# A change to a kernel

A Trainium2 kernel in raw Bass. Each change is traced through the code before it is run; then its result is given, and at the end why.

## The inputs

From the reference program:

~~~python
D_MODEL = 1024
BATCH = 1
SEQ = 256
DEPTH = 1
CHUNK = 64
D_MIX = D_MODEL
GM_GROUPS = 8
GM_GROUP_DIM = 64
GM_WIDTH = GM_GROUPS * GM_GROUP_DIM
GM_BLOCK = 128
DN_HEADS = 4
DN_HEAD_DIM = 128
DN_WIDTH = DN_HEADS * DN_HEAD_DIM
DN_CONV = 4
D_IN = 2 * GM_WIDTH + 4 * DN_WIDTH + 2 * DN_HEADS
D_FF = 2816
EPS = 1e-6
DEPTH_2 = 2
HEAD_DIM = 64
FOX_HEADS = 8
FOX_WIDTH = FOX_HEADS * HEAD_DIM
POOL_GROUPS = 4
POOL_WINDOWS = (2, 4, 8, 16)
POOL_WIDTH = D_MODEL - FOX_WIDTH
POOL_GROUP_DIM = POOL_WIDTH // POOL_GROUPS
Q_BLOCK = 128
IN_COLS = 4 * FOX_WIDTH + FOX_HEADS + POOL_WIDTH
SPLITS = (FOX_WIDTH, 2 * FOX_WIDTH, 3 * FOX_WIDTH, 4 * FOX_WIDTH, 4 * FOX_WIDTH + FOX_HEADS)
RWKV_HEADS = D_MODEL // HEAD_DIM
DECAY_LORA = 64
AAA_LORA = 64
MV_LORA = 32
GATE_LORA = 160
D_FF_2 = -(-(8 * D_MODEL) // (3 * 256)) * 256
RMS_EPS = 1e-6
GN_EPS = 64e-5
N_EVEN = (DEPTH_2 + 1) // 2
N_ODD = DEPTH_2 // 2
_drawn_inputs = setup_inputs
def setup_inputs(seed=0):
    out = dict(first_inputs(seed))
    for name, value in second_inputs(seed + 1).items():
        if name != "x":
            out[name + "_2"] = value
    return out
def setup_inputs(seed=0):
    import zlib
    import numpy as np
    out = dict(_drawn_inputs(seed))
    spreads = {}
    factors = {'gm_ln_b': 6.432,
     'hy_q_gain_2': 4.054,
     'hy_k_gain_2': 4.273,
     'rw_k_k_2': 6.054,
     'rw_ln_b_2': 6.831}
    for name, (base, spread) in spreads.items():
        noise = np.random.default_rng([zlib.crc32(name.encode()), seed]).standard_normal(out[name].shape)
        drawn = base * np.exp(spread * noise) if base else spread * noise
        out[name] = __import__('jax').numpy.asarray(drawn.astype(out[name].dtype))
    for name, factor in factors.items():
        out[name] = (out[name] * factor).astype(out[name].dtype)
    return out
~~~

## The kernel

This version passes the check below. Parts that the changes do not touch are left out, as marked.

~~~python
import itertools
from contextlib import ExitStack
import numpy as np
import concourse.bass as bass
from concourse import mybir
P = 128
TOK = 256
TT = TOK // P
D = 1024
KT = D // P
FF = 2816
GROUPS = FF // 256
CHUNK_COLS = 2048
RAW = 3
SPLIT = 3
# ... lines 16 to 20 left out
AX_X = mybir.AxisListType.X
# ... lines 22 to 45 left out
STAGES = [("ffn", 0), ("mix1", 0), ("ffn", 1), ("rms", 0), ("fox", 0), ("ffn", 2), ("rwkv", 0), ("ffn", 3)]
# ... lines 47 to 98 left out
    cols, at = [], {}
    n = 0
    for name, m in parts.items():
        at[name] = n
# ... lines 103 to 123 left out
VEC_AT = {}
# ... lines 125 to 141 left out
def build(nc, stream, consts, vectors, x_in, rows, kept_x, out):
    names = stream_plan(STAGES)
    CH = {name: c for c, name in enumerate(names)}
    NCH = len(names)
    PLAIN = {c for name, c in CH.items() if name[0] in ("w_in", "rw") or name in (("lora", 0, 0), ("lora", 0, 1))}
    used_after = {("lora", 0, 2): CH[("rw", 0, 11)] + 0.5, **{("w_out", 0, j): CH[("w_in", 0, 1)] + 0.1 * (j + 1) for j in range(3)}}
    use_order = sorted(range(NCH), key=lambda c: used_after.get(names[c], c))
    USE = {c: place for place, c in enumerate(use_order)}
    SLOT = {c: c % SPLIT for c in range(NCH)}
    for j in range(3):
        SLOT[CH[("w_out", 0, j)]] = (CH[("w_out", 0, 3)] + j) % SPLIT
    LOWS = list(itertools.accumulate(int(c not in PLAIN) for c in range(NCH)))
    ctx = ExitStack()
    with ctx:
        def sb(name, shape, dt=F32):
            return ctx.enter_context(nc.sbuf_tensor(name, shape, dt))
        def sem(name):
            return ctx.enter_context(nc.semaphore(name))
        raw = sb("raw", [P, RAW, CHUNK_COLS])
        whi = sb("whi", [P, SPLIT, CHUNK_COLS], F32R)
        wlo = sb("wlo", [P, SPLIT, CHUNK_COLS], F32R)
# ... lines 163 to 169 left out
        MORE_AT = H_AT + 2 * KT * TOK
        ARENA = MORE_AT + 3072
        with ExitStack() as below:
            f_both = below.enter_context(nc.sbuf_tensor("f_both", [P, 2, KT, TOK], F32R))
            f_hi, f_lo = f_both[:, 0, :, :], f_both[:, 1, :, :]
            below.enter_context(nc.sbuf_tensor("between", [P, H_AT - 2 * KT * TOK], F32))
            hhi = below.enter_context(nc.sbuf_tensor("hhi", [P, KT, TOK], F32R))
            hlo = below.enter_context(nc.sbuf_tensor("hlo", [P, KT, TOK], F32R))
        arena = sb("arena", [P, ARENA])
        psum = ctx.enter_context(nc.psum_tensor("psum", [P, 8, 512], F32))
        def const(name, n=P):
            return con[:, CONST_AT[name]:CONST_AT[name] + n]
        def area(at, *shape):
            n = int(np.prod(shape))
            assert at + n <= ARENA, (at, shape)
            v = arena[:, at:at + n]
            if len(shape) == 2:
                v = v.rearrange("p (a b) -> p a b", a=shape[0])
            if len(shape) == 3:
                v = v.rearrange("p (a b c) -> p a b c", a=shape[0], b=shape[1])
            return v
# ... lines 191 to 200 left out
        def s(name):
            if name not in S:
                S[name] = sem(name)
            return S[name]
# ... lines 205 to 209 left out
        x_ready = S["x_ready"]
        high_made, low_made, chunk_used = S["high_made"], S["low_made"], S["chunk_used"]
# ... lines 212 to 223 left out
        def high(eng, c, i=None):
# ... lines 225 to 233 left out
        x_base = {}
# ... lines 235 to 247 left out
        def three_passes(out, w_hi, w_lo, h_hi, h_lo, weights_stand, start, stop, skip=False):
            if weights_stand:
                nc.tensor.matmul(out, w_hi, h_hi, start=start, stop=False, skip_group_check=skip)
                nc.tensor.matmul(out, w_hi, h_lo, start=False, stop=False, skip_group_check=skip)
                return nc.tensor.matmul(out, w_lo, h_hi, start=False, stop=stop, skip_group_check=skip)
            nc.tensor.matmul(out, h_hi, w_hi, start=start, stop=False, skip_group_check=skip)
            nc.tensor.matmul(out, h_hi, w_lo, start=False, stop=False, skip_group_check=skip)
            return nc.tensor.matmul(out, h_lo, w_hi, start=False, stop=stop, skip_group_check=skip)
# ... lines 256 to 271 left out
        def columns_out(slot, bank, hi=hhi, lo=hlo, halves=(0, 1), wait=None):
# ... lines 273 to 280 left out
        def idle_constants(count, bank):
            for _ in range(count):
                nc.tensor.matmul(psum[:, bank, 0:256], const("ident"), con[:, 0:256], start=True, stop=True)
        def tokens_out(slot, bank, hi=hhi, lo=hlo, n=256, halves=(0, 1), order=range(KT), wait=None, between=None):
            for m in halves:
                for k in order:
                    if wait and m == 0:
                        wait(k)
                    if between:
                        between(m, k)
                    w = (slice(None), slot, slice(k * 256, k * 256 + n))
                    t = (slice(None), k, slice(m * P, m * P + P))
                    mm = three_passes(psum[:, bank, m * 256:m * 256 + n], whi[w], wlo[w], hi[t], lo[t],
                                      False, k == order[0], k == order[-1])
            return mm
# ... lines 296 to 310 left out
        for st_, n_ in norm_of.items():
            scale_at[n_ + 1] = scale_at[n_] + {"fox": 7, "rwkv": 3}.get(st_[0], 4)
            root_at[n_ + 1] = root_at[n_] + (2 if st_[0] == "fox" else 1)
        NORMS = ["ffn1_norm", "mix_norm", "ffn2_norm", "mix_norm_2a", "ffn_norm_2a", "mix_norm_2b", "ffn_norm_2b"]
# ... lines 315 to 347 left out
        def halves_scalar(eng, n, stage, gain, h=hhi, amid=None):
# ... lines 349 to 426 left out
                ins = nc.vector.tensor_scalar(diagonal[:, m, :], const("ident"), stat[:, 4 + m:5 + m], None, ALU.mult)
# ... lines 428 to 446 left out
                mm = nc.tensor.transpose(psum[:, k // 2, at:at + P], x[:, m, k * P:(k + 1) * P], const("ident"))
# ... lines 448 to 470 left out
        def right_half(eng, c, g, which, i=None, f=0):
# ... lines 472 to 569 left out
                ins = nc.vector.tensor_scalar(diagonal[:, m, :], const("ident"), stat[:, 4 + m:5 + m], None, ALU.mult)
# ... lines 571 to 579 left out
        def turn_piece(eng, n, stage, j):
            if stage:
                eng.wait_ge(x_ready, 4 * (stage - 1) + j + 1)
            else:
                eng.wait_ge(S["x_loaded"], 16)
            for k in (2 * j, 2 * j + 1):
                for m in range(TT):
                    at = (k % 2) * 256 + m * P
                    mm = nc.tensor.transpose(psum[:, TURN_BANK[j], at:at + P], x[:, m, k * P:(k + 1) * P], const("ident"))
            mm.then_inc(S["turned"], 1)
# ... lines 590 to 714 left out
        def ffn_vector(eng, f, n, next_lows=None):
# ... lines 716 to 766 left out
        def bank2(b):
            return psum[:, b, :].rearrange("p (a n) -> p a n", a=2)
        bank_read = {6: s("bank_read6"), 7: s("bank_read7")}
        PROJ = {}
# ... lines 771 to 773 left out
        def proj_bank(name):
            return 6 + PROJ[name] % 2
        def plain_loaded(eng, c):
            eng.wait_ge(raw_loaded[c % RAW], 16 * (c // RAW + 1))
        def plain_columns(slot, bank, h, wait=None, parts=range(4)):
# ... lines 779 to 786 left out
        def plain_tokens(slot, bank, h, wait=None, n=256, parts=range(4), between=None):
# ... lines 788 to 823 left out
        def out_tensor(eng, kind, ready, order, n, stage):
            for j in range(4):
                c = CH[(kind, 0, j)]
                eng.wait_ge(low_made, LOWS[c])
                if j < 2:
                    eng.wait_ge(bank_read[6 + j], sum(1 for n_, q_ in PROJ.items() if USE[CH[n_]] < USE[c] and q_ % 2 == j))
                else:
                    eng.wait_ge(x_ready, x_base[kind] + j - 1)
                wait = (lambda k: eng.wait_ge(ready, order[k])) if j == 0 else None
                tokens_out(SLOT[c], 6 + j % 2, order=list(order), wait=wait).then_inc(chunk_used, 1)
                if j:
                    turn_piece(eng, n, stage, j - 1)
        h_first = area(H_AT, KT, TOK)
        hs = area(MORE_AT, KT, TOK)
# ... lines 838 to 877 left out
        W_IN = lambda j: ("w_in", 0, j)
        half_rows = lambda c: slice((c % 2) * 64, (c % 2) * 64 + 64)
        INVERSE_BANK = (0, 3)
        MIXED_BANK = (5, 0)
# ... lines 882 to 943 left out
            def gate(j):
                projected(eng, W_IN(j))
                zc = zg[:, :, (j - 10) * 256:(j - 10) * 256 + 256]
                read(nc.scalar.activation(zc, bank2(proj_bank(W_IN(j))), ACT.Silu), W_IN(j))
# ... lines 948 to 975 left out
        def mix1_vector(eng, st):
# ... lines 977 to 998 left out
            def first_conv():
                eng.wait_ge(bank_read[6], 1)
                for k in (3, 2, 1, 0):
                    for t in (4, 5):
                        if k == 3:
                            ins = nc.vector.tensor_scalar(qkv[:, t, :], cin[:, t - 4, 3:259], tap(3, t), None, ALU.mult)
                        else:
                            ins = nc.vector.scalar_tensor_tensor(out=qkv[:, t, :], in0=cin[:, t - 4, k:k + 256], scalar=tap(k, t),
# ... lines 1007 to 1010 left out
            def conv(j):
                projected(eng, W_IN(j))
                src = bank2(proj_bank(W_IN(j)))
                for back in range(4):
                    for i in range(2):
                        t = QKV[j] + i
                        if back == 0:
                            ins = nc.vector.tensor_scalar(qkv[:, t, :], src[:, i, :], tap(3, t), None, ALU.mult)
                        else:
                            ins = nc.vector.scalar_tensor_tensor(out=qkv[:, t, back:TOK], in0=src[:, i, 0:TOK - back],
# ... lines 1021 to 1064 left out
            def level(n_):
                for g in range(2):
                    eng.wait_ge(s("m1_tsum"), 2 * n_ + g + 1)
                    e, sums = slice(4 * g, 4 * g + 4), bank8(INVERSE_BANK[g])[:, 0:4, :]
                    if n_ == len(LEVELS) - 1:
                        nc.vector.tensor_tensor(TTm[:, e, :], TTm[:, e, :], sums, ALU.add).then_inc(s("m1_tnew"), 1)
                    else:
                        nc.vector.tensor_tensor(Tm[:, e, :], Tm[:, e, :], sums, ALU.add).then_inc(s("m1_tnew"), 1)
                        eng.wait_ge(s("m1_tnew"), 2 * n_ + g + 1)
                        nc.vector.transpose(flat(TTm, g), flat(Tm, g)).then_inc(s("m1_tturned"), 1)
# ... lines 1075 to 1133 left out
            for m in range(2):
                ins = nc.vector.tensor_scalar(va[:, m, :], va[:, m, :], mv[:, 2 * m:2 * m + 1], lnr[:, 2 + m:3 + m],
                                              ALU.subtract, ALU.mult)
            steps(ins)
            for k, op in enumerate((ALU.mult, ALU.add)):
                ins = nc.vector.tensor_tensor(va, va, lnp[:, k:k + 1, :].broadcast_to((P, 2, 512)), op)
# ... lines 1140 to 1157 left out
            for m in range(2):
                eng.wait_ge(s("m1_mixed"), m + 1)
                ins = nc.vector.tensor_tensor(osq[:, m, :].rearrange("p (a n) -> p a n", a=4), bank4(MIXED_BANK[m]), gbias, ALU.add)
            steps(ins)
            def gated(j):
                name = W_IN(j)
                eng.wait_ge(bank_read[proj_bank(name)], PROJ[name] // 2 + 1)
                ys = yraw[:, 2 * j:2 * j + 2, :].rearrange("p a (m n) -> p a m n", m=2)
                by = osq.rearrange("p m (a n) -> p a m n", a=4)[:, 2 * j:2 * j + 2, :, :]
                nc.vector.tensor_tensor(ys, ys, by, ALU.mult).then_inc(s("m1_gated"), 1)
# ... lines 1168 to 1179 left out
        def mix1_tensor(eng, st):
# ... lines 1181 to 1187 left out
                    mm = nc.tensor.transpose(bank4(4 + b)[:, g, :], ws[:, 4 * b + g, :], const("ident"))
# ... lines 1189 to 1225 left out
            def turned(t0, m):
                for h in range(4):
                    mm = nc.tensor.transpose(bank4((2, 5)[m])[:, h, :], qkv[:, t0 + h, m * P:(m + 1) * P], const("ident"))
                mm.then_inc(s("m1_kvturned"), 1)
# ... lines 1230 to 1376 left out
        U = area(10240, 4, 272)
# ... lines 1378 to 1395 left out
        def fox_scalar(eng, highs, st):
# ... lines 1397 to 1400 left out
            N = lambda j: ("hy_w_in", 0, j)
# ... lines 1402 to 1412 left out
            for at, eps in ((eps_q, 64 * EPS), (eps_k, EPS)):
                ins = nc.scalar.activation(stat[:, at:at + 2], stat[:, 50:52], ACT.Square, scale=float(np.sqrt(eps)))
            steps(ins)
            def root(j):
                eng.wait_ge(s("m2_sums"), j + 1)
                for m in range(2):
                    part, eps = slice(8 * j + 4 * m, 8 * j + 4 * m + 4), (eps_q if j < 2 else eps_k) + m
                    nc.scalar.activation(qk_root[:, part], qk_sq[:, part], ACT.Sqrt, scale=1.0 if j < 2 else 1.0 / 64,
                                         bias=stat[:, eps:eps + 1]).then_inc(s("m2_root"), 1)
            def values(j):
                projected(eng, N(j))
                for m in range(2):
                    ins = nc.scalar.activation(fv[:, m, (j - 4) * 256:(j - 4) * 256 + 256], bank2(proj_bank(N(j)))[:, m, :],
                                               ACT.Copy, scale=stat[:, 4 + m:5 + m])
                read(ins, N(j))
            def exps(u):
# ... lines 1429 to 1433 left out
                for k, h in enumerate(heads):
                    nc.scalar.activation(FP[:, u % 2, k * keys:(k + 1) * keys], FL[:, u % 2, k * keys:(k + 1) * keys], ACT.Exp,
                                         scale=-1.0, bias=fneg[:, 4 * u + k:4 * u + k + 1], accum_out=fsum[:, 8 * m + h:8 * m + h + 1])\
# ... lines 1437 to 1461 left out
            for b in range(2):
                eng.wait_ge(s("m2_turned"), b + 1)
                nc.scalar.activation(fqk[:, 2 * b:2 * b + 2, :], bank2(b), ACT.Copy,
                                     scale=vec[:, VEC_AT["q_gain"]:VEC_AT["q_gain"] + 1]).then_inc(s("m2_unit"), 1)
# ... lines 1466 to 1485 left out
            for j in (6, 7):
                projected(eng, N(j))
                for m in range(2):
                    ins = nc.scalar.activation(fog[:, m, (j - 6) * 256:(j - 6) * 256 + 256], bank2(proj_bank(N(j)))[:, m, :],
# ... lines 1490 to 1492 left out
            for b in range(2):
                eng.wait_ge(s("m2_pooled"), b + 1)
                for g in (2 * b, 2 * b + 1):
                    nc.scalar.activation(hhi[:, 4 + g, :], bank2(b)[:, g % 2, :], ACT.Copy,
                                         scale=vec[:, VEC_AT["pool_scale"] + g:VEC_AT["pool_scale"] + g + 1])\
# ... lines 1498 to 1501 left out
        def fox_vector(eng, st):
            halves_vector(eng, norm_of[st], STAGES.index(st), VEC_AT["fox_gain"], R_fox)
            steps = Steps(eng, "dve_step")
            N = lambda j: ("hy_w_in", 0, j)
# ... lines 1506 to 1539 left out
            for t in (U, WA, WB):
                ins = nc.vector.memset(t[:, :, 0:16], 0.0)
            steps(ins)
            def pool_sums():
                for j in (9, 10):
                    eng.wait_ge(bank_read[proj_bank(N(j))], PROJ[N(j)] // 2 + 1)
                src = U
                for g0, dst in enumerate((WA, WB, WA, WB)):
# ... lines 1548 to 1550 left out
                    src = dst
# ... lines 1552 to 1579 left out
            for m in range(2):
                eng.wait_ge(s("m2_pv"), 2 if m == 0 else 6)
                steps(nc.vector.reciprocal(frec[:, 8 * m:8 * m + 8], fsum[:, 8 * m:8 * m + 8]))
                y3 = yo[:, m, :].rearrange("p (h d) -> p h d", h=8)
# ... lines 1584 to 1601 left out
        def fox_tensor(eng, st):
            N = lambda j: ("hy_w_in", 0, j)
# ... lines 1604 to 1648 left out
                nc.tensor.matmul(psum[:, 4, 8 * m:8 * m + 8], f_n[:, m * P:m * P + P], const("ident", 8)[0:8, :], start=True, stop=False)
                mm = nc.tensor.matmul(psum[:, 4, 8 * m:8 * m + 8], f_l[:, m * P:m * P + P], const("ident", 8)[0:8, :],
                                      start=False, stop=True)
# ... lines 1652 to 1685 left out
                    mm = nc.tensor.transpose(bank4(2 + u % 2)[:, k, :], FP[:, u % 2, k * P:(k + 1) * P], const("ident"))
# ... lines 1687 to 1747 left out
        vt = area(10240, 2, D)
        roots = area(10240, 8, 256)
        shifted = area(12288, 8, 256)
        variant_x = [area(H_AT + KT * TOK * i, KT, TOK) for i in range(2)]
# ... lines 1752 to 1754 left out
        bk = [area(at, 2, D) for at in (6144, 14336)]
# ... lines 1756 to 1762 left out
        LT_level = [area(20480 + 512 * q, 8, 64) for q in range(2)]
        R_all, U_all = (area(at, 2, 8, 64) for at in (4096, 5120))
        Z, Z_decayed = area(21504, 8, 64), area(22016, 8, 64)
# ... lines 1766 to 1774 stand in the diff
        lw = area(20488, 3, 256)
        V_AT = lambda name, k: vec[:, VEC_AT[name] + k:VEC_AT[name] + k + 1]
        VARIANTS = (1, 4, 5, 2, 0, 3)
# ... lines 1778 to 1792 stand in the diff
            if v < 3:
                eng.wait_ge(s("rw_first"), v + 1)
            else:
                eng.wait_ge(chunk_used, USE[CH[RW(FIRST_OF[v] + 3)]] + 1)
        def counted(eng, name, k, chunk):
            if k < 4:
                eng.wait_ge(s(name), 2 * k)
            else:
                eng.wait_ge(s(name), 7)
                eng.wait_ge(chunk_used, chunk + 1)
        head_rows = lambda h: slice(64 * h, 64 * h + 64)
        sum_bank = lambda c, h: 6 + (h + c) % 2
        def rwkv_scalar(eng, highs, st):
            n, stage = norm_of[st], STAGES.index(st)
# ... lines 1807 to 1809 left out
            for b in range(4):
                eng.wait_ge(S["turned"], 4 * n + b + 1)
                for k in (2 * b, 2 * b + 1):
                    nc.scalar.activation(ht[:, k, 1:257], psum[:, b, (k % 2) * 256:(k % 2) * 256 + 256], ACT.Copy,
                                         scale=V_AT(NORMS[n], k)).then_inc(S["h_high"], 1)
            eng.wait_ge(s("rw_first"), 2)
            nc.scalar.activation(lw[0:64, 0, :], psum[0:64, 0, 0:256], ACT.Tanh).then_inc(s("rw_lw"), 1)
            nc.scalar.activation(lw[64:128, 0, :], psum[64:128, 0, 256:512], ACT.Copy).then_inc(s("rw_lw"), 1)
# ... lines 1818 to 1821 left out
            nc.scalar.activation(gm_hi, lw[:, 1, :], ACT.Copy).then_inc(S["rw_lw"], 1)
            nc.scalar.activation(gt_hi[0:32], lw[0:32, 2, :], ACT.Copy).then_inc(S["rw_lw"], 1)
            for k in range(8):
# ... lines 1825 to 1827 left out
                nc.scalar.activation(sw[:, k, :], bank2(2 + b)[:, k % 2, :], ACT.Sigmoid, bias=V_AT("w0", k)).then_inc(s("rw_sig"), 1)
                nc.scalar.activation(aa[:, k, :], bank2(4 + b)[:, k % 2, :], ACT.Sigmoid, bias=V_AT("a0", k)).then_inc(s("rw_sig"), 1)
            def root(b):
                eng.wait_ge(s("rw_sums"), b + 1)
                nc.scalar.activation(roots[:, 2 * b:2 * b + 2, :], bank2(b), ACT.Sqrt).then_inc(s("rw_root"), 1)
            for j in range(4):
# ... lines 1834 to 1842 left out
                nc.scalar.activation(roots[:, 2 * j:2 * j + 2, :], kk[:, 2 * j:2 * j + 2, :], ACT.Square).then_inc(s("rw_sq"), 1)
# ... lines 1844 to 1854 left out
            nc.scalar.activation(sw, sums, ACT.Exp, scale=DECAY).then_inc(s("rw_exp"), 1)
            eng.wait_ge(s("rw_exp"), 2)
            nc.scalar.activation(sums, sums, ACT.Exp, scale=-DECAY).then_inc(s("rw_exp"), 1)
# ... lines 1858 to 1862 left out
            def copy_bk(m, b):
                eng.wait_ge(s("rw_bkturned"), 4 * m + b + 1)
                nc.scalar.activation(bk[m][:, b // 2, (b % 2) * 512:(b % 2) * 512 + 512], psum[:, 2 + b, :], ACT.Copy)\
                    .then_inc(s("rw_bk"), 1)
            def copy_x(m, n):
                for q in range(2):
                    eng.wait_ge(s("rw_xsum"), at_level(m, n, q) + 1)
                    nc.scalar.activation(X_half[q], bank8(q), ACT.Copy).then_inc(s("rw_x"), 1)
            def copy_r(c):
                r = slice((c % 2) * 64, (c % 2) * 64 + 64)
                for h in range(2):
                    eng.wait_ge(s("rw_state_sum"), state_summed[c][h])
                    nc.scalar.activation(R_all[r, h, :, :].rearrange("p t d -> p (t d)"), psum[head_rows(h), sum_bank(c, h), :], ACT.Copy)\
                        .then_inc(s("rw_r"), 1)
            def copy_u(c):
                r = slice((c % 2) * 64, (c % 2) * 64 + 64)
                for h in range(2):
                    eng.wait_ge(s("rw_usum"), 2 * c + h + 1)
                    nc.scalar.activation(U_all[r, h, :, :].rearrange("p t d -> p (t d)"), psum[head_rows(h), 4 + h, :], ACT.Copy)\
# ... lines 1882 to 1909 stand in the diff
                if n_ >= 3:
                    for b in range(4):
                        copy_bk(n_ - 3, b)
            copy_r(0)
            eng.wait_ge(s("x_kept"), 16)
            for n_ in range(len(LEVELS)):
# ... lines 1916 to 1922 left out
                if n_ == 3:
                    copy_u(1)
                if n_ == 4:
# ... lines 1926 to 1952 stand in the diff
            scaled_rows(eng, n)
            steps(nc.vector.memset(ht[:, :, 0:1], 0.0))
            def mix_tile(v, k):
                mu = VEC_AT["mu"] + 8 * VARIANTS[v] + k
                nc.vector.scalar_tensor_tensor(out=variant_x[v % 2][:, k, :], in0=shifted[:, k, :], scalar=vec[:, mu:mu + 1],
                                               in1=ht[:, k, 1:257], op0=ALU.mult, op1=ALU.add).then_inc(s("rw_mixed"), 1)
            for b in range(4):
                eng.wait_ge(S["h_high"], 8 * n + 2 * b + 2)
                for k in (2 * b, 2 * b + 1):
                    nc.vector.tensor_tensor(shifted[:, k, :], ht[:, k, 0:256], ht[:, k, 1:257], ALU.subtract)\
# ... lines 1963 to 1974 left out
            nc.vector.tensor_tensor(gm_lo, lw[:, 1, :], gm_hi.bitcast(F32), ALU.subtract).then_inc(s("rw_lwlo"), 1)
            nc.vector.tensor_tensor(gt_lo[0:32], lw[0:32, 2, :], gt_hi[0:32].bitcast(F32), ALU.subtract).then_inc(S["rw_lwlo"], 1)
            mix_variant(4)
            eng.wait_ge(s("rw_sig"), 16)
            for k in range(8):
                ins = nc.vector.tensor_tensor_scan(sums[:, k, :], const("restart", TOK), sw[:, k, :], 0.0, ALU.mult, ALU.add)
            steps(ins)
            nc.vector.tensor_tensor(sw, sums, sw, ALU.subtract).then_inc(s("rw_before"), 1)
            for k in range(8):
                ins = nc.vector.tensor_scalar(rr[:, k, :], aa[:, k, :], 1.0, V_AT("k_a", k), ALU.subtract, ALU.mult)
# ... lines 1985 to 1991 left out
            for j in range(4):
                name = RW(4 + j)
                eng.wait_ge(bank_read[proj_bank(name)], PROJ[name] // 2 + 1)
                for k in (2 * j, 2 * j + 1):
                    nc.vector.tensor_scalar(kk[:, k, :], kx[:, k, :], V_AT("k_k", k), None, ALU.mult).then_inc(s("rw_kk"), 1)
                eng.wait_ge(s("rw_kk"), 2 * j + 2)
                k = slice(2 * j, 2 * j + 2)
                nc.vector.scalar_tensor_tensor(out=kx[:, k, :], in0=rr[:, k, :], scalar=1.0, in1=kx[:, k, :],
                                               op0=ALU.add, op1=ALU.mult).then_inc(s("rw_kx"), 1)
# ... lines 2001 to 2008 left out
            for j in range(0, 4):
                eng.wait_ge(bank_read[proj_bank(RW(j))], PROJ[RW(j)] // 2 + 1)
            eng.wait_ge(s("rw_kx"), 4)
            eng.wait_ge(s("rw_mixed"), 48)
            for k in range(8):
                nc.vector.scalar_tensor_tensor(out=rk[:, k, :], in0=rr[:, k, :], scalar=V_AT("r_k", k), in1=kx[:, k, :],
                                               op0=ALU.mult, op1=ALU.mult).then_inc(s("rw_rk"), 1)
            eng.wait_ge(s("rw_exp"), 2)
            steps(nc.vector.tensor_tensor(aa, aa, sw, ALU.mult))
            eng.wait_ge(s("rw_rk"), 8)
            steps(nc.vector.tensor_tensor(kx, kx, sw, ALU.mult))
# ... lines 2020 to 2027 stand in the diff
                eng.wait_ge(s("rw_scores"), 4 * m + 2 * i_ + q + 1)
                for h in range(2):
                    nc.vector.tensor_tensor(into[:, 4 * h:4 * h + 4, :], bank4(2 + 2 * q + h), four(const("half_before_upto")),
                                            ALU.mult).then_inc(s("rw_masked"), 1)
            def start_turned(m, q):
                eng.wait_ge(s("rw_masked"), 8 * m + 2 * q + 2)
                steps(nc.vector.tensor_tensor(TTr_half[m][q], LR[m][q][:, :, 0:64], over8("half1"), ALU.mult))
                steps(nc.vector.tensor_tensor(TTr_half[m][q], over8("half_ident"), TTr_half[m][q], ALU.add))
# ... lines 2036 to 2045 left out
            def level_half(m, n, q):
                eng.wait_ge(s("rw_tsum"), at_level(m, n, q) + 1)
                if n == len(LEVELS) - 1:
                    nc.vector.tensor_tensor(TTr_half[m][q], TTr_half[m][q], bank8(q), ALU.add).then_inc(s("rw_tnew"), 1)
                else:
                    nc.vector.tensor_tensor(T_half[q], T_half[q], bank8(q), ALU.add).then_inc(s("rw_tnew"), 1)
                    eng.wait_ge(s("rw_tnew"), at_level(m, n, q) + 1)
                    nc.vector.transpose(TTr_half[m][q].rearrange("p e n -> p (e n)"),
                                        T_half[q].rearrange("p e n -> p (e n)")).then_inc(s("rw_tturned"), 1)
            def level(m, n):
                for q in range(2):
                    level_half(m, n, q)
            def next_state(c):
                eng.wait_ge(s("rw_zsum"), c + 1)
                if c:
                    eng.wait_ge(s("rw_zdecayed"), c)
                    nc.vector.tensor_tensor(Z, Z_decayed, bank8(2), ALU.add).then_inc(s("rw_z"), 1)
                else:
# ... lines 2064 to 2084 stand in the diff
            first_start(0)
            masked_scores(0, 0, 0)
            first_start(1)
            level_half(0, 0, 0)
            masked_scores(0, 0, 1)
            level_half(0, 0, 1)
# ... lines 2091 to 2099 stand in the diff
                        masked_scores(1, n_ - 1, q)
            for q in range(2):
                start(1, q)
            for n_ in range(len(LEVELS)):
                if n_ == 1:
# ... lines 2105 to 2147 stand in the diff
            n = norm_of[st]
            idle_constants(6, 3)
            norm_tensor(eng, n)
            idle_constants(1, 7)
            def first(v, bank, half, c, at, width, stride):
                plain_loaded(eng, c)
                for k in range(KT):
                    eng.wait_ge(s("rw_mixed"), 8 * v + k + 1)
                    mm = nc.tensor.matmul(psum[0:width, bank, half * 256:half * 256 + 256],
                                          raw[:, c % RAW, at + k * stride:at + k * stride + width], variant_x[v % 2][:, k, :],
                                          start=k == 0, stop=k == KT - 1)
# ... lines 2159 to 2161 left out
            first(2, 1, 0, L0, P, P, 256).then_inc(chunk_used, 1)
            first(2, 1, 1, L1, D, 32, 32).then_inc(s("rw_first"), 1)
# ... lines 2164 to 2173 left out
            mm.then_inc(chunk_used, 1)
# ... lines 2175 to 2180 left out
            for j in range(4):
                project(eng, RW(4 + j), plain_columns, h=variant_x[1], wait=made(3) if j == 0 else None)
# ... lines 2183 to 2200 left out
            def scores(m, i_, q):
# ... lines 2202 to 2204 left out
                src = (aa, kx)[i_]
# ... lines 2206 to 2221 left out
                        mm = nc.tensor.transpose(bank4(2 + b)[:, k, :], bkT[m][i_][:, at:at + P], const("ident"))
# ... lines 2223 to 2295 left out
            def state_from_values(c):
# ... lines 2297 to 2301 left out
                if c == 2:
                    eng.wait_ge(s("rw_bk"), 8)
# ... lines 2304 to 2308 left out
            def state_from_u(c):
                m, r = c // 2, slice((c % 2) * 64, (c % 2) * 64 + 64)
                eng.wait_ge(s("rw_ub"), 2 * c + 2)
# ... lines 2312 to 2317 left out
            def y_early(c):
# ... lines 2319 to 2321 left out
                if c:
                    for t in range(8):
                        for h in (1 - c % 2, c % 2):
                            d = slice(64 * h, 64 * h + 64)
                            mm = nc.tensor.matmul(bank8(sum_bank(c, h))[d, t, :], rr[d, t, tok], Z[d, t, :], start=t == 0, stop=False,
# ... lines 2327 to 2330 left out
                for i, (t, h) in enumerate(same[:2] + [th for pair in zip(other[:6], same[2:]) for th in pair] + other[6:]):
# ... lines 2332 to 2334 left out
                    nc.tensor.matmul(bank8(sum_bank(c, h))[head_rows(h), t, :], AK[m][t // 4][r, 4 * h + t % 4, 64:128],
                                     vt[r, m, col:col + 64], start=c == 0 and t == 0, stop=False, skip_group_check=True)
            def y_late(c):
                m, r = c // 2, slice((c % 2) * 64, (c % 2) * 64 + 64)
                eng.wait_ge(s("rw_ub"), 2 * c + 2)
                for t in range(8):
                    for h in range(2):
# ... lines 2342 to 2348 stand in the diff
                scores(0, 0, q)
            level_x(0, 0, (0,))
            scores(0, 1, 0)
            level_t(0, 0, (0,))
            level_x(0, 0, (1,))
            level_t(0, 0, (1,))
            scores(0, 1, 1)
            for n_ in range(1, len(LEVELS)):
# ... lines 2357 to 2361 left out
                level_t(0, n_)
                if n_ < 3:
                    scores(1, n_ - 1, 1)
# ... lines 2365 to 2372 stand in the diff
                if n_ == 0:
                    u_solve(0)
                if n_ == 1:
# ... lines 2376 to 2390 left out
                    state_from_values(1)
                    u_from_values(2)
                if n_ == 3:
# ... lines 2394 to 2406 stand in the diff
            eng.wait_ge(s("rw_lwlo"), 2)
# ... lines 2408 to 2413 stand in the diff
            u_from_values(3)
            u_from_state(3)
# ... lines 2416 to 2443 stand in the diff
                over8 = const(f"half{LEVELS[n]}", 64).rearrange("p (a n) -> p a n", a=1).broadcast_to((P, 8, 64))
                for q in range(2):
# ... lines 2446 to 2449 left out
            def to_tokens(m, i_):
                pcb = pc[:, :, 2 * m:2 * m + 2].rearrange("p k (c a) -> p k c a", a=1).broadcast_to((P, 8, 2, 64))
                nc.gpsimd.tensor_tensor(bkT[m][i_].rearrange("p (k c t) -> p k c t", k=8, c=2),
                                        (aa, kx)[i_][:, :, m * P:(m + 1) * P].rearrange("p k (c t) -> p k c t", c=2), pcb, ALU.mult)\
                    .then_inc(s("rw_bkT"), 1)
            def decayed(c):
                eng.wait_ge(s("rw_z"), c)
                nc.gpsimd.tensor_tensor(Z_decayed, Z, pc[:, :, c:c + 1].broadcast_to((P, 8, 64)), ALU.mult)\
# ... lines 2458 to 2471 left out
        def _(sp):
# ... lines 2473 to 2480 left out
            def load(c):
                if c - RAW in PLAIN:
                    sp.wait_ge(chunk_used, USE[c - RAW] + 1)
# ... lines 2484 to 2608 left out
~~~

## The check

Each version is built for the chip and then run in the instruction-level simulator with its race detector on. The run must end, and the outputs must be finite and agree with the reference within bounds. A version can fail by a data race, a semaphore race, a deadlock, NaN or inf, wrong values, a read of memory that it has not written, or a refusal by the build. The simulator fills memory that was never written with NaN and refuses most reads of bytes that still belong to an earlier tile.

## Change 1, to the kernel above

~~~diff
--- before.py
+++ after.py
@@ -1766,9 +1766,12 @@
         s3m = area(22528, 512)
         pc = s3m[:, 0:32].rearrange("p (k c) -> p k c", k=8)
         bonus = s3m[:, 32:64]
-        gsum, gmean, gvar, groot, gscale = (s3m[:, 64 + 32 * k:96 + 32 * k] for k in range(5))
+        vsum, vbonus, gvar, groot, gscale = (s3m[:, 64 + 32 * k:96 + 32 * k] for k in range(5))
         Y = x
         yt = area(0, 8, 256)
+        gate_copy = area(6144, 8, 256)
+        bv = area(8192, 2, D)
+        bv_gated = area(16384, 8, 256)
         ysq = area(12288, 2, D)
         gm_hi, gm_lo = ahi[:, 1, 0, :], alo[:, 1, 0, :]
         gt_hi, gt_lo = ahi[:, 1, 1, :], alo[:, 1, 1, :]
@@ -1778,15 +1781,12 @@
         FIRST_OF = {3: 4, 4: 0, 5: 8}
         RW = lambda j: ("rw", 0, j)
         L0, L1, L2 = (CH.get(("lora", 0, j)) for j in range(3))
-        TURNED = [(4, 5), (6, 7), (0, 1), (4, 5)]
+        GATE_BANK, BONUS_BANK, TURNED = (0, 1, 2, 1), (3, 0, 3, 0), (4, 5, 2, 3)
+        LATE_SUMS = {at_: i_ + 1 for i_, at_ in enumerate((("y", 0), ("y", 1), ("g", 0), ("y", 2), ("g", 1), ("y", 3), ("g", 2)))}
         PASSES = [(m, q) for m in range(2) for q in range(2)]
         values_summed = {1: 3, 2: 6, 3: 11}
         state_summed = {0: (1, 2), 1: (4, 5), 2: (8, 9), 3: (12, 13)}
         y_state_summed = {1: 7, 2: 10, 3: 14}
-        def first_of_piece(w):
-            return w + 1 if w < 2 else 2 * w + 1
-        def second_of_piece(w):
-            return w + 3 if w < 2 else 2 * w + 2
         def at_level(m, n, q):
             return 10 * m + 2 * n + q
         def variant_used(eng, v):
@@ -1882,28 +1882,36 @@
                         .then_inc(s("rw_ub"), 1)
             def copy_y(c):
                 m, r = c // 2, slice((c % 2) * 64, (c % 2) * 64 + 64)
-                eng.wait_ge(s("rw_ysum"), c + 1)
+                eng.wait_ge(s("rw_late_sum"), LATE_SUMS[("y", c)])
                 for h in range(2):
                     nc.scalar.activation(Y[r, m, :].rearrange("p (t h d) -> p t h d", t=8, h=2)[:, :, h, :],
                                          psum[head_rows(h), sum_bank(c, h), :].rearrange("p (t d) -> p t d", t=8), ACT.Copy)\
                         .then_inc(s("rw_y"), 1)
             def squares(w):
                 m, q = PASSES[w]
-                eng.wait_ge(s("rw_moments"), first_of_piece(w))
+                eng.wait_ge(s("rw_y"), 4 * m + 4)
                 cols = slice(q * 512, q * 512 + 512)
                 nc.scalar.activation(ysq[:, m, cols], Y[:, m, cols], ACT.Square).then_inc(s("rw_roots"), 1)
+            def late_squares(c):
+                r = slice((c % 2) * 64, (c % 2) * 64 + 64)
+                eng.wait_ge(s("rw_late_sum"), LATE_SUMS[("y", c)])
+                for h in range(2):
+                    nc.scalar.activation(ysq[r, 1, :].rearrange("p (t h d) -> p t h d", t=8, h=2)[:, :, h, :],
+                                         psum[head_rows(h), sum_bank(c, h), :].rearrange("p (t d) -> p t d", t=8), ACT.Square)\
+                        .then_inc(s("rw_roots"), 1)
             def deviation(w):
-                eng.wait_ge(s("rw_moments"), second_of_piece(w))
+                eng.wait_ge(s("rw_moments"), w + 1)
                 hs = slice(8 * w, 8 * w + 8)
                 nc.scalar.activation(groot[:, hs], gvar[:, hs], ACT.Sqrt, scale=1.0 / 64, bias=stat[:, 59:60])\
                     .then_inc(s("rw_roots"), 1)
-            def normed_turned(b):
-                eng.wait_ge(s("rw_out"), b + 1)
-                for k in (2 * b, 2 * b + 1):
-                    nc.scalar.activation(yt[:, k, :], bank2(TURNED[b][0])[:, k % 2, :], ACT.Identity, scale=V_AT("ln_w", k),
-                                         bias=V_AT("ln_b", k)).then_inc(s("rw_yt"), 1)
+            def gate(b):
+                if b < 3:
+                    eng.wait_ge(s("rw_late_sum"), LATE_SUMS[("g", b)])
+                else:
+                    eng.wait_ge(chunk_used, USE[L2] + 1)
+                nc.scalar.activation(gate_copy[:, 2 * b:2 * b + 2, :], bank2(GATE_BANK[b]), ACT.Copy).then_inc(s("rw_gate"), 1)
             def y_high(b):
-                eng.wait_ge(s("rw_gated"), b + 1)
+                eng.wait_ge(s("rw_gated"), b + 5)
                 nc.scalar.activation(hhi[:, 2 * b:2 * b + 2, :], yt[:, 2 * b:2 * b + 2, :], ACT.Copy).then_inc(s("rw_yhi"), 1)
             for n_ in range(len(LEVELS)):
                 copy_x(0, n_)
@@ -1926,27 +1934,27 @@
                     copy_y(1)
             copy_r(2)
             copy_u(2)
-            for piece in range(2):
-                squares(piece)
+            gate(0)
+            squares(0)
+            squares(1)
             copy_y(2)
             copy_r(3)
-            for piece in range(2):
-                deviation(piece)
+            late_squares(2)
+            deviation(0)
+            deviation(1)
             copy_u(3)
+            gate(1)
+            late_squares(3)
             copy_y(3)
-            squares(2)
             deviation(2)
-            normed_turned(0)
-            squares(3)
+            gate(2)
             deviation(3)
-            normed_turned(1)
+            gate(3)
             y_high(0)
-            normed_turned(2)
-            y_high(1)
-            normed_turned(3)
+            eng.wait_ge(s("rw_out"), 8)
             eng.dma_start(x[:, :, :].rearrange("p m d -> p (m d)"), kept_x).then_inc(s("x_back"), 16)
-            y_high(2)
-            y_high(3)
+            for b in range(1, 4):
+                y_high(b)
         def rwkv_vector(eng, st):
             n = norm_of[st]
             steps = Steps(eng, "dve_step")
@@ -2020,8 +2028,22 @@
             eng.wait_ge(s("rw_exp"), 3)
             steps(nc.vector.tensor_tensor(rr, rr, sums, ALU.mult))
             nc.vector.tensor_copy(pc, sums.rearrange("p k (c t) -> p k c t", c=4)[:, :, :, 63]).then_inc(s("rw_scaled"), 1)
+            heads_of = lambda v, j: v.rearrange("p (m j h) -> p m j h", m=2, j=4)[:, :, j, :]
+            values_of = lambda j: vt[:, :, j * 256:(j + 1) * 256].rearrange("p m (h d) -> p m h d", h=4)
+            def value_sums(j):
+                eng.wait_ge(bank_read[proj_bank(RW(8 + j))], PROJ[RW(8 + j)] // 2 + 1)
+                steps(nc.vector.tensor_reduce(heads_of(vsum, j), values_of(j), AX_X, ALU.add))
+            def centre_values(j):
+                means = heads_of(vsum, j).rearrange("p m (h a) -> p m h a", a=1).broadcast_to((P, 2, 4, 64))
+                nc.vector.scalar_tensor_tensor(out=values_of(j), in0=means, scalar=-1.0 / 64, in1=values_of(j),
+                                               op0=ALU.mult, op1=ALU.add).then_inc(s("rw_scaled"), 1)
+            for j in range(2):
+                value_sums(j)
+                centre_values(j)
             eng.wait_ge(s("rw_bonus_sum"), 1)
             nc.vector.tensor_copy(bonus, psum[:, 4, 0:32]).then_inc(s("rw_scaled"), 1)
+            value_sums(2)
+            centre_values(2)
             over8 = lambda name: const(name, 64).rearrange("p (a n) -> p a n", a=1).broadcast_to((P, 8, 64))
             def masked_scores(m, i_, q):
                 into = (LR, AK)[i_][m][q]
@@ -2064,21 +2086,19 @@
                     nc.vector.tensor_copy(Z, bank8(2)).then_inc(s("rw_z"), 1)
             over64 = lambda v: v.rearrange("p (h a) -> p h a", a=1).broadcast_to((P, 8, 64))
             piece = lambda t, w: t[:, PASSES[w][0], PASSES[w][1] * 512:PASSES[w][1] * 512 + 512].rearrange("p (h d) -> p h d", h=8)
-            def centre(w):
-                eng.wait_ge(s("rw_y"), 4 * PASSES[w][0] + 4)
-                y3, hs = piece(Y, w), slice(8 * w, 8 * w + 8)
-                steps(nc.vector.tensor_reduce(gsum[:, hs], y3, AX_X, ALU.add))
-                steps(nc.vector.tensor_scalar(gmean[:, hs], gsum[:, hs], 1.0 / 64, None, ALU.mult))
-                nc.vector.tensor_tensor(y3, y3, over64(gmean[:, hs]), ALU.subtract).then_inc(s("rw_moments"), 1)
-            def bonus_v(w):
-                eng.wait_ge(s("rw_ysum"), 2 * PASSES[w][0] + 2)
-                v3 = piece(vt, w)
-                nc.vector.tensor_tensor(v3, v3, over64(bonus[:, 8 * w:8 * w + 8]), ALU.mult).then_inc(s("rw_yn"), 1)
+            def bonus_scaled(w):
+                if w == 0:
+                    eng.wait_ge(s("rw_bkT"), 4)
+                    eng.wait_ge(s("rw_scaled"), 6)
+                    steps(nc.vector.scalar_tensor_tensor(out=vbonus, in0=vsum, scalar=1.0 / 64, in1=bonus, op0=ALU.mult, op1=ALU.mult))
+                steps(nc.vector.tensor_tensor(piece(bv, w), piece(vt, w), over64(bonus[:, 8 * w:8 * w + 8]), ALU.mult))
+            def bonus_whole(w):
+                nc.vector.tensor_tensor(piece(bv, w), piece(bv, w), over64(vbonus[:, 8 * w:8 * w + 8]), ALU.add).then_inc(s("rw_yn"), 1)
             def variance(w):
-                eng.wait_ge(s("rw_roots"), first_of_piece(w))
+                eng.wait_ge(s("rw_roots"), (1, 2, 8, 8)[w])
                 nc.vector.tensor_reduce(gvar[:, 8 * w:8 * w + 8], piece(ysq, w), AX_X, ALU.add).then_inc(s("rw_moments"), 1)
             def normed(w):
-                eng.wait_ge(s("rw_roots"), second_of_piece(w))
+                eng.wait_ge(s("rw_roots"), (5, 6, 9, 10)[w])
                 y3, hs = piece(Y, w), slice(8 * w, 8 * w + 8)
                 steps(nc.vector.reciprocal(gscale[:, hs], groot[:, hs]))
                 nc.vector.tensor_tensor(y3, y3, over64(gscale[:, hs]), ALU.mult).then_inc(s("rw_yn"), 1)
@@ -2091,9 +2111,12 @@
             masked_scores(0, 1, 0)
             masked_scores(0, 1, 1)
             for n_ in range(1, len(LEVELS)):
+                if n_ == 3:
+                    value_sums(3)
                 if n_ == 4:
                     for q in range(2):
                         start_turned(1, q)
+                    centre_values(3)
                 level(0, n_)
                 if n_ < 3:
                     for q in range(2):
@@ -2105,43 +2128,55 @@
                     next_state(0)
                 if n_ == 4:
                     next_state(1)
-                level(1, n_)
-            for w in range(2):
-                centre(w)
-            next_state(2)
-            for w in range(2):
-                variance(w)
-            for w in range(2):
-                bonus_v(w)
-            for w in range(2):
-                normed(w)
-            for w in range(2, 3):
-                centre(w)
-                variance(w)
-                bonus_v(w)
-                normed(w)
-            bonus_v(3)
-            def gated(b):
+                level_half(1, n_, 0)
+                if n_ < 4:
+                    bonus_scaled(n_)
+                level_half(1, n_, 1)
+                if n_ < 4:
+                    bonus_whole(n_)
+            def gated_bonus(b):
+                if b == 0:
+                    eng.wait_ge(s("rw_late_sum"), LATE_SUMS[("y", 1)])
+                eng.wait_ge(s("rw_out"), b + 1)
+                eng.wait_ge(s("rw_gate"), b + 1)
+                for k in (2 * b, 2 * b + 1):
+                    ins = nc.vector.scalar_tensor_tensor(out=bv_gated[:, k, :], in0=bank2(BONUS_BANK[b])[:, k % 2, :],
+                                                         scalar=V_AT("ln_b", k), in1=gate_copy[:, k, :], op0=ALU.add, op1=ALU.mult)
+                ins.then_inc(s("rw_gated"), 1)
+            def gated_y(b):
+                eng.wait_ge(s("rw_out"), b + 5)
+                for k in (2 * b, 2 * b + 1):
+                    ins = nc.vector.scalar_tensor_tensor(out=yt[:, k, :], in0=bank2(TURNED[b])[:, k % 2, :], scalar=V_AT("ln_w", k),
+                                                         in1=gate_copy[:, k, :], op0=ALU.mult, op1=ALU.mult)
+                steps(ins)
+            def whole(b):
                 k = slice(2 * b, 2 * b + 2)
-                eng.wait_ge(s("rw_yt"), 2 * b + 2)
-                eng.wait_ge(chunk_used, USE[L2] + 1)
-                steps(nc.vector.tensor_tensor(yt[:, k, :], yt[:, k, :], bank2(TURNED[b][1]), ALU.add))
-                nc.vector.tensor_tensor(yt[:, k, :], yt[:, k, :], bank2(b), ALU.mult).then_inc(s("rw_gated"), 1)
+                eng.wait_ge(s("rw_gated"), b + 1)
+                nc.vector.tensor_tensor(yt[:, k, :], yt[:, k, :], bv_gated[:, k, :], ALU.add).then_inc(s("rw_gated"), 1)
             def y_low(b):
                 k = slice(2 * b, 2 * b + 2)
                 eng.wait_ge(s("rw_yhi"), b + 1)
                 nc.vector.tensor_tensor(hlo[:, k, :], yt[:, k, :], hhi[:, k, :].bitcast(F32), ALU.subtract)\
                     .then_inc(s("rw_ylo"), 1)
-            centre(3)
-            gated(0)
-            variance(3)
-            normed(3)
-            gated(1)
-            y_low(0)
-            gated(2)
-            y_low(1)
-            gated(3)
-            y_low(2)
+            next_state(2)
+            variance(0)
+            variance(1)
+            gated_bonus(0)
+            normed(0)
+            normed(1)
+            gated_bonus(1)
+            for w in (2, 3):
+                variance(w)
+            for w in (2, 3):
+                normed(w)
+            gated_bonus(2)
+            gated_y(0)
+            gated_bonus(3)
+            whole(0)
+            for b in range(1, 4):
+                gated_y(b)
+                y_low(b - 1)
+                whole(b)
             y_low(3)
             eng.wait_ge(s("x_back"), 16)
         def rwkv_tensor(eng, st):
@@ -2342,7 +2377,7 @@
                         q, e = t // 4, 4 * h + t % 4
                         mm = nc.tensor.matmul(bank8(sum_bank(c, h))[head_rows(h), t, :], LR[m][q][r, e, 64:128], U_all[r, h, t, :], start=False,
                                               stop=True, skip_group_check=True)
-                mm.then_inc(s("rw_ysum"), 1)
+                mm.then_inc(s("rw_late_sum"), 1)
             eng.wait_ge(s("rw_root"), 4)
             eng.wait_ge(s("rw_scaled"), 2)
             for q in range(2):
@@ -2365,8 +2400,7 @@
                 else:
                     turn(n_ - 3, 1)
                 if n_ == 3:
-                    for j in (10, 11):
-                        eng.wait_ge(bank_read[proj_bank(RW(j))], PROJ[RW(j)] // 2 + 1)
+                    eng.wait_ge(s("rw_scaled"), 6)
                     u_from_values(0)
             for n_ in range(len(LEVELS)):
                 level_x(1, n_)
@@ -2394,13 +2428,19 @@
                     y_early(1)
             def gates(b):
                 for k in range(2):
-                    o = bank2(b)[:, k, :]
+                    o = bank2(GATE_BANK[b])[:, k, :]
                     at = (2 * b + k) * P
                     w = (slice(None), L2 % SPLIT, slice(at, at + P))
                     three_passes(o, whi[w], wlo[w], gm_hi, gm_lo, True, True, False)
                     w = (slice(0, 32), L2 % SPLIT, slice(D + at, D + at + P))
                     mm = three_passes(o, whi[w], wlo[w], gt_hi[0:32], gt_lo[0:32], True, False, True)
-                return mm
+                mm.then_inc(s("rw_late_sum") if b < 3 else chunk_used, 1)
+            def turned(src, b, bank):
+                for k in range(2):
+                    for m in range(2):
+                        mm = nc.tensor.transpose(psum[:, bank, k * 256 + m * P:k * 256 + m * P + P],
+                                                 src[:, m, (2 * b + k) * P:(2 * b + k + 1) * P], const("ident"))
+                mm.then_inc(s("rw_out"), 1)
             u_from_state(2)
             state_from_values(2)
             eng.wait_ge(low_made, LOWS[L2])
@@ -2408,6 +2448,9 @@
             eng.wait_ge(s("rw_tnew"), at_level(1, len(LEVELS) - 1, 0) + 1)
             gates(0)
             u_solve(2)
+            eng.wait_ge(s("rw_bk"), 8)
+            eng.wait_ge(s("rw_yn"), 4)
+            turned(bv, 0, BONUS_BANK[0])
             y_early(2)
             state_from_u(2)
             y_late(2)
@@ -2416,28 +2459,48 @@
             eng.wait_ge(s("rw_tnew"), at_level(1, len(LEVELS) - 1, 1) + 1)
             gates(1)
             u_solve(3)
+            eng.wait_ge(s("rw_gate"), 1)
+            turned(bv, 1, BONUS_BANK[1])
             y_early(3)
             y_late(3)
             eng.wait_ge(s("rw_z"), 3)
             gates(2)
-            gates(3).then_inc(chunk_used, 1)
+            eng.wait_ge(s("rw_gated"), 1)
+            turned(bv, 2, BONUS_BANK[2])
+            eng.wait_ge(s("rw_gate"), 2)
+            gates(3)
+            eng.wait_ge(s("rw_gated"), 2)
+            turned(bv, 3, BONUS_BANK[3])
+            eng.wait_ge(s("rw_ub"), 8)
+            eng.wait_ge(s("rw_yn"), 7)
+            turned(Y, 0, TURNED[0])
+            turned(Y, 1, TURNED[1])
+            eng.wait_ge(s("rw_gate"), 3)
+            eng.wait_ge(s("rw_yn"), 8)
+            turned(Y, 2, TURNED[2])
+            eng.wait_ge(s("rw_gated"), 3)
+            turned(Y, 3, TURNED[3])
+            idle_constants(8, 7)
+            outs = [CH[("rw_o", 0, j)] for j in range(4)]
+            for j in range(2):
+                eng.wait_ge(low_made, LOWS[outs[j]])
             for b in range(4):
-                if b == 0:
-                    eng.wait_ge(s("rw_ub"), 8)
-                if b == 1:
-                    eng.wait_ge(s("rw_y"), 8)
-                if b == 2:
-                    eng.wait_ge(s("rw_gated"), 2)
-                if b % 2 == 0:
-                    eng.wait_ge(s("rw_yn"), 6 + b)
-                for bank, src in zip(TURNED[b], (Y, vt)):
-                    for k in range(2):
-                        for m in range(2):
-                            mm = nc.tensor.transpose(psum[:, bank, k * 256 + m * P:k * 256 + m * P + P],
-                                                     src[:, m, (2 * b + k) * P:(2 * b + k + 1) * P], const("ident"))
-                mm.then_inc(s("rw_out"), 1)
-            eng.wait_ge(s("rw_gated"), 2)
-            out_tensor(eng, "rw_o", s("rw_ylo"), {k: k // 2 + 1 for k in range(KT)}, n + 1, STAGES.index(st) + 1)
+                eng.wait_ge(s("rw_ylo"), b + 1)
+                for j in range(2):
+                    for m in range(TT):
+                        for k in (2 * b, 2 * b + 1):
+                            w, t = (slice(None), SLOT[outs[j]], slice(k * 256, k * 256 + 256)), (slice(None), k, slice(m * P, m * P + P))
+                            mm = three_passes(psum[:, 6 + j, m * 256:m * 256 + 256], whi[w], wlo[w], hhi[t], hlo[t], False,
+                                              (k, m) == (0, 0), k == KT - 1, skip=True)
+                    if b == 3:
+                        mm.then_inc(chunk_used, 1)
+            stage = STAGES.index(st) + 1
+            turn_piece(eng, n + 1, stage, 0)
+            for j in (2, 3):
+                eng.wait_ge(low_made, LOWS[outs[j]])
+                eng.wait_ge(x_ready, x_base["rw_o"] + j - 1)
+                tokens_out(SLOT[outs[j]], 6 + j % 2).then_inc(chunk_used, 1)
+                turn_piece(eng, n + 1, stage, j - 1)
         def rwkv_pool(eng):
             eng.wait_ge(s("rw_scaled"), 1)
             def level_mask(m, n):
~~~

### Trace

1. Hunks in order.
- Areas: `gsum, gmean` become `vsum, vbonus`. New are `gate_copy` (6144..8191), `bv` (8192..10239) and `bv_gated` (16384..18431).
- Tables: `GATE_BANK` (0,1,2,1), `BONUS_BANK` (3,0,3,0), `TURNED` (4,5,2,3), `LATE_SUMS`. The piece counters go.
- Scalar: `copy_y` waits on `rw_late_sum`; `late_squares` and `gate` are new; order is changed.
- Vector: `value_sums` and `centre_values` on `vt`, with four extra `rw_scaled` increments around the bonus copy; `bonus_scaled`/`bonus_whole` inside the level loop; new tail.
- Tensor: `rw_ysum` becomes `rw_late_sum`; the wait before `u_from_values(0)` becomes `rw_scaled` 6; `turned` is new; the output projection runs by piece.

2. Arithmetic. Is dropping `centre` on Y sound? Values become v − mean over each head's 64 columns. State, u and y are linear in the value columns, so Y has zero mean per head. `vsum` is indexed 16m+4j+h, and `bonus[:, 8w:8w+8]` with w=2m+q is 16m+head, so they agree. `bv` is bonus·(v−mean) + bonus·vsum/64, which is bonus·v. The tail gives (bonus·v + ln_b)·gate + y·ln_w·gate, the old expression. The values are right.

3. Operands. `centre_values` has in0 [P,2,4,64] with a zero last step and in1 in SBUF, with an immediate scalar. `gated_bonus` has one PSUM tensor and one SBUF tensor, the per-partition scalar in SBUF. The PSUM rule of at most one tensor input holds.

4. `rw_roots` on scalar: squares 0,1 give 1,2; `late_squares(2)` gives 4; deviations 0,1 give 5,6; `late_squares(3)` gives 8; deviations 2,3 give 9,10. The vector waits (1,2,8,8) and (5,6,9,10) fit exactly. `rw_moments` is now w+1 from the variances alone, and `deviation(w)` waits for w+1.

5. `rw_late_sum`: tensor order is y0, y1, g0, y2, g1, y3, g2, as in `LATE_SUMS`; `gates(3)` raises `chunk_used`. The y1 call lies in left-out lines, and `copy_y(1)` always needed it. One engine raises this semaphore, in order.

6. `rw_yn` is 4 after the `bonus_whole` calls, then 5 to 8. `turned(Y,0)` reads columns 0..255 of both halves, which needs pieces 0 and 2: value 7. `turned(Y,2)` needs piece 3: value 8. `rw_out` is 1..4 for `bv`, 5..8 for Y; `rw_gated` is 1..4 for the bonus, 5..8 for `whole`. The waits `b + 1` and `b + 5` match.

7. Late banks. Bank 0: `gates(0)`, then bonus 1 after `rw_gate` 1, then bonus 3 after `rw_gated` 2. Bank 1: `gates(3)` after `rw_gate` 2. Bank 3: bonus 0 after `rw_bk` 8, bonus 2 after `rw_gated` 1, Y3 after `rw_gated` 3. Bank 2: `gates(2)` after `rw_z` 3, Y2 after `rw_gate` 3. Bank 4 for Y0 comes after `rw_ub` 8. All reuse here is ordered.

8. Late deadlock. `gated_bonus(0)` needs `rw_out` 1 and `rw_gate` 1; both come before anything that needs `rw_gated`. `gates(3)` needs `rw_gate` 2, which scalar raises before `late_squares(3)`. `gated_y(0)` needs `rw_out` 5, behind `rw_gated` 2 and `rw_yn` 7, all earlier on vector. No cycle appears.

9. Areas. `gate_copy` lies on `bk[0]`, last read for the states of chunks 0 and 1; `gate(0)` waits for g0, which stands behind those matmuls. `x` is refilled after `rw_out` 8, behind all Y transposes. The former owners of 8192 and 16384 are declared in left-out lines; the waits `rw_bkT` 4 and y1 point at them.

10. Output projection. `start` is true only at `(k, m) == (0, 0)`, clearing the bank's bits; the m=1 columns first overwrite, then accumulate, as the Trainium skill's PSUM page describes for disjoint columns. `chunk_used` rises twice at b=3, in j order.

11. Now `rw_scaled`. Before: the `pc` copy gives 1, the bonus copy gives 2. Pool waits for 1. The new wait for 6 equals `pc` + bonus + four centres, so the printed raisers are the whole count. New vector order: `pc` 1, `centre_values(0)` 2, `centre_values(1)` 3, bonus 4, `centre_values(2)` 5, `centre_values(3)` 6.

12. Who else waits on it? Tensor, as an unchanged context line:
`eng.wait_ge(s("rw_scaled"), 2)` followed by `for q in range(2): scores(0, 0, q)`.
Before, value 2 meant that `nc.vector.tensor_copy(bonus, psum[:, 4, 0:32])` was complete. Now 2 is met after `centre_values(0)`, while vector still has `value_sums(1)`, `centre_values(1)`, a wait on `rw_bonus_sum` and the bonus copy ahead.

13. Does `scores` touch bank 4? `masked_scores` reads `bank4(2 + 2 * q + h)`: q=0 gives banks 2 and 3, q=1 gives 4 and 5. So `scores(0, 0, 1)` writes bank 4, where the bonus sums stand in columns 0..31.

14. Does anything else order that write after the bonus read? `rw_root` 4 is scalar's and comes earlier. `rw_masked` from `masked_scores(0, 0, 0)` follows the bonus copy on vector, but a wait on it ahead of `scores(0, 0, 1)` would make the two bank pairs pointless, and none is printed. Three lines at the head of `scores` are left out. Among printed lines nothing holds the write: tensor goes from the bonus matmuls through `scores(0, 0, 0)` into bank 4 while vector may still be centring or copying. The PSUM page calls a TensorE write beside a VectorE read of one bank and quadrant a collision, and a `start` would replace the sums.

15. Wait 6 before `u_from_values(0)`: `centre_values(3)` stands before `level(0, 4)` on vector, and tensor reaches the wait inside n_=3, behind nothing that vector still needs for that centre. `start_turned(1, q)` needs masked scores (1,0) already issued for n_<3. No hang.

16. Weighing: arithmetic, counters and late banks hold. The one break is the stale count of 2 on `rw_scaled`, which no longer covers the bonus read of bank 4. The forecast is a data race in PSUM bank 4 between `scores(0, 0, 1)` and the bonus copy; the left-out head of `scores` is the remaining doubt.

Verdict before the run: it fails with a data race (chance of passing: 24 in 100).

### Result

The version was refused by the build.

~~~text
AssertionError: scalar_tensor_tensor: in0 lowers to [[30208, 128], [16, 2], [1, 4], [0, 64]], which has 3 free dimensions of more than one element; the compiler back end takes at most two besides the partition dimension (contiguous dimensions merge: slice or rearrange the operand so that they do, or issue one scalar_tensor_tensor per outer index) (the compiler back end: "ScalarTensorTensor instruction requires 2D or 3D inputs")
  line 2617, in build: @block.vector
  line 2637, in _: rwkv_vector(dve, st)
  line 2042, in rwkv_vector: centre_values(j)
  line 2038, in centre_values: nc.vector.scalar_tensor_tensor(out=values_of(j), in0=means, scalar=-1.0 / 64, in1=values_of(j),
~~~

## Trying a fix

The build refuses the `scalar_tensor_tensor` in `centre_values`. Its `in0=means` has free dimensions 2, 4 and 64 with steps 16, 1 and 0. The halves of `vsum` lie 16 apart while four heads span only 4, and the zero step of the broadcast cannot merge with the head step, so three dimensions remain where two are allowed. The `broadcast_to((P, 2, 4, 64))` line sets this off. One instruction per token half leaves 4 by 64. The increment must stay on the second one, since the waits count one per call. No other printed `scalar_tensor_tensor` of the change has the slip: the rest are flat or one tile wide. Steps 11 to 14 also found the stale count 2 before `scores`: the bonus copy is now the fourth increment, so that wait has to be 4.

~~~diff
--- before.py
+++ after.py
@@ -2035,7 +2035,9 @@
                 steps(nc.vector.tensor_reduce(heads_of(vsum, j), values_of(j), AX_X, ALU.add))
             def centre_values(j):
-                means = heads_of(vsum, j).rearrange("p m (h a) -> p m h a", a=1).broadcast_to((P, 2, 4, 64))
-                nc.vector.scalar_tensor_tensor(out=values_of(j), in0=means, scalar=-1.0 / 64, in1=values_of(j),
-                                               op0=ALU.mult, op1=ALU.add).then_inc(s("rw_scaled"), 1)
+                for m in range(2):
+                    means = heads_of(vsum, j)[:, m, :].rearrange("p (h a) -> p h a", a=1).broadcast_to((P, 4, 64))
+                    v3 = values_of(j)[:, m, :, :]
+                    ins = nc.vector.scalar_tensor_tensor(out=v3, in0=means, scalar=-1.0 / 64, in1=v3, op0=ALU.mult, op1=ALU.add)
+                ins.then_inc(s("rw_scaled"), 1)
             for j in range(2):
                 value_sums(j)
@@ -2380,5 +2382,5 @@
                 mm.then_inc(s("rw_late_sum"), 1)
             eng.wait_ge(s("rw_root"), 4)
-            eng.wait_ge(s("rw_scaled"), 2)
+            eng.wait_ge(s("rw_scaled"), 4)
             for q in range(2):
                 scores(0, 0, q)
~~~

Each half of `means` lowers to 4 by 64, within the limit, and `rw_scaled` still ends at 6. Count 4 puts the bonus copy before bank 4 is overwritten. It adds no likely deadlock, because the vector engine already passes `value_sums(2)` before it masks any scores. The remaining risk is a race in the new area reuse or in left-out lines that the refused build never reached; a pass is somewhat more likely than a failure. Chance of passing: 66 in 100.

The patched version passed the check.

The run confirms that the split `centre_values` builds and that waiting for count 4 adds no deadlock; the patched version was not run on a chip. The patch cures the refusal. No run tested the wait for 4 alone, and its need rests partly on the left-out head of `scores`. It also holds `scores(0, 0, 0)`, in banks 2 and 3, behind the bonus copy, as the wait for 2 did before the change.

## Why change 1 failed

The deciding rule is the build's: a `scalar_tensor_tensor` operand may keep at most two free dimensions of more than one element after merging, and two such neighbours merge only where the outer step equals the inner step times the inner count. Before the change no line centred the values. `centre` worked on Y with a `tensor_tensor` over one piece of 8 heads by 64, so this operand did not exist.

A second rule concerns the count. Where one engine raises a semaphore in order, a wait for a value covers an instruction that carries one of the increments only while that instruction is among the increments that reach the value. The bonus copy used to be the second of two, and centres placed ahead of it take its number. The refusal comes as the instruction is created, so the unpatched version's run shows nothing of this.

On a chip. The build refuses this version, so no program exists and nothing reaches a chip.

The trace in hindsight. Step 3 went wrong. It read "in0 [P,2,4,64] with a zero last step and in1 in SBUF, with an immediate scalar", and passed the operand on memory and scalar kind without counting its dimensions after merging. The view `"p (m j h) -> p m j h"` already shows that m and h cannot merge once one j is picked.

Steps 11 to 14 found a second fault that likely stands in this version, though no run showed it; the patched version waits for 4 instead. Step 16 was wrong to call the stale count "the one break": the operand of step 3 is another. The refusal came first, so the forecast was right that the version fails and wrong about how.

To carry over. When a change adds a `scalar_tensor_tensor` on a sliced, rearranged or broadcast view, write each operand as step and count, merge what is contiguous, and check that at most two free dimensions remain.
